# Two-layer decoder: chunked relative-bias attention, then forgetting attention

A Trainium2 kernel in Tile, and a series of changes to it. Each change is traced through the code, then its result is given.

The kernel runs 256 tokens through two attention layers, each handled as 16 groups of two heads, followed by output projections and a final norm. TensorE multiplies fp32 values split into `F32R` high and low parts. `Feed` loads weight blocks on the SP queue into three `raw` slots, splits them on ScalarE and VectorE, and keeps up to four split blocks ready. Attention for a group is a Python generator (`side_a`, `side_b`) whose pieces, from one `yield` to the next, are woven between the matmul blocks of later units by step tables such as `A_SECOND`. Large tensors share 16 slots of `big`, attention scratch lives in one-buffer tags of `att`, Tile supplies the semaphores, and from `g == 2` of layer A on `tc.manual_schedule()` keeps the written order.

## The reference

~~~python
import jax, jax.numpy as jnp
from jax import lax
import numpy as np
D_MODEL = 2048
BATCH = 1
SEQ = 256
DEPTH = 2
CHUNK = 64
EXPAND = 2
D_INNER = EXPAND * D_MODEL
HEAD_DIM = 128
N_HEADS = D_INNER // HEAD_DIM
N_LEFT_CHUNKS = 8
BAND = (N_LEFT_CHUNKS + 1) * CHUNK
REL_CLIP = 256
N_REL = 2 * REL_CLIP + 1
Q_BLOCK = 128
N_A_LAYERS = DEPTH // 2
N_B_LAYERS = DEPTH - N_A_LAYERS
EPS = 1e-6
NEG_INF = -1e30
kernel_name = "yoco_chunked_relbias_forgetting_attn"
def rms_norm(x, g):
    xf = x.astype(jnp.float32)
    y = xf * lax.rsqrt(jnp.mean(xf * xf, axis=-1, keepdims=True) + EPS)
    return (y * g.astype(jnp.float32)).astype(x.dtype)
def split_heads(t):
    return t.reshape(t.shape[0], t.shape[1], N_HEADS, HEAD_DIM)
def chunked_relbias_attention(q, k, v, rel_bias):
    b, s = q.shape[0], q.shape[1]
    n_chunks = s // CHUNK
    pad = N_LEFT_CHUNKS * CHUNK
    k_pad = jnp.pad(k, ((0, 0), (pad, 0), (0, 0), (0, 0)))
    v_pad = jnp.pad(v, ((0, 0), (pad, 0), (0, 0), (0, 0)))
    qi = jnp.arange(CHUNK)[:, None]
    kj = jnp.arange(BAND)[None, :]
    rel_idx = jnp.clip(pad + qi - kj, -REL_CLIP, REL_CLIP) + REL_CLIP
    bias = rel_bias.astype(jnp.float32)[:, rel_idx]
    scale = HEAD_DIM ** -0.5
    band_pos = jnp.arange(BAND)
    def one_chunk(c):
        start = c * CHUNK
        q_c = lax.dynamic_slice_in_dim(q, start, CHUNK, axis=1)
        k_c = lax.dynamic_slice_in_dim(k_pad, start, BAND, axis=1)
        v_c = lax.dynamic_slice_in_dim(v_pad, start, BAND, axis=1)
        sc = jnp.einsum('bqhd,bkhd->bhqk', q_c, k_c).astype(jnp.float32) * scale + bias
        valid = (start + band_pos) >= pad
        sc = jnp.where(valid[None, None, None, :], sc, NEG_INF)
        p = jax.nn.softmax(sc, axis=-1).astype(v.dtype)
        return jnp.einsum('bhqk,bkhd->bqhd', p, v_c)
    out = lax.map(one_chunk, jnp.arange(n_chunks))
    return jnp.moveaxis(out, 0, 1).reshape(b, s, N_HEADS, HEAD_DIM)
def forgetting_attention(q, k, v, cum_logf_h):
    s = q.shape[1]
    scale = HEAD_DIM ** -0.5
    outs = []
    for i in range(s // Q_BLOCK):
        q0 = i * Q_BLOCK
        end = q0 + Q_BLOCK
        q_b = q[:, q0:end]
        k_b = k[:, :end]
        v_b = v[:, :end]
        sc = jnp.einsum('bqhd,bkhd->bhqk', q_b, k_b).astype(jnp.float32) * scale
        decay = cum_logf_h[:, :, q0:end, None] - cum_logf_h[:, :, None, :end]
        causal = (q0 + jnp.arange(Q_BLOCK))[:, None] >= jnp.arange(end)[None, :]
        sc = jnp.where(causal[None, None], sc + decay, NEG_INF)
        p = jax.nn.softmax(sc, axis=-1).astype(v.dtype)
        outs.append(jnp.einsum('bhqk,bkhd->bqhd', p, v_b))
    return jnp.concatenate(outs, axis=1)
def setup_inputs(seed: int = 0) -> dict:
    key = jax.random.key(seed)
    ks = jax.random.split(key, 16)
    f32 = jnp.float32
    d_scale = D_MODEL ** -0.5
    out_scale = 0.5 * D_INNER ** -0.5
    x = jax.random.normal(ks[0], (BATCH, SEQ, D_MODEL), f32)
    a_norm = 1.0 + 0.02 * jax.random.normal(ks[1], (N_A_LAYERS, D_MODEL), f32)
    a_w_in = d_scale * jax.random.normal(ks[2], (N_A_LAYERS, D_MODEL, 4 * D_INNER), f32)
    a_rel_bias = 0.1 * jax.random.normal(ks[3], (N_A_LAYERS, N_HEADS, N_REL), f32)
    a_w_out = out_scale * jax.random.normal(ks[4], (N_A_LAYERS, D_INNER, D_MODEL), f32)
    kv_norm = 1.0 + 0.02 * jax.random.normal(ks[5], (D_MODEL,), f32)
    kv_w = d_scale * jax.random.normal(ks[6], (D_MODEL, 2 * D_INNER), f32)
    f_w = d_scale * jax.random.normal(ks[7], (D_MODEL, N_HEADS), f32)
    f_b = jnp.linspace(1.0, 5.0, N_HEADS, dtype=f32) + 0.1 * jax.random.normal(ks[8], (N_HEADS,), f32)
    b_norm = 1.0 + 0.02 * jax.random.normal(ks[9], (N_B_LAYERS, D_MODEL), f32)
    b_w_in = d_scale * jax.random.normal(ks[10], (N_B_LAYERS, D_MODEL, 2 * D_INNER), f32)
    b_w_out = out_scale * jax.random.normal(ks[11], (N_B_LAYERS, D_INNER, D_MODEL), f32)
    final_norm = 1.0 + 0.02 * jax.random.normal(ks[12], (D_MODEL,), f32)
    return {"x": x, "a_norm": a_norm, "a_w_in": a_w_in, "a_rel_bias": a_rel_bias,
            "a_w_out": a_w_out, "kv_norm": kv_norm, "kv_w": kv_w, "f_w": f_w,
            "f_b": f_b, "b_norm": b_norm, "b_w_in": b_w_in, "b_w_out": b_w_out,
            "final_norm": final_norm}
def reference(x, a_norm, a_w_in, a_rel_bias, a_w_out, kv_norm, kv_w, f_w, f_b,
              b_norm, b_w_in, b_w_out, final_norm):
    b, s, _ = x.shape
    k_sh = v_sh = cum_logf_h = None
    for layer in range(DEPTH):
        if layer < N_A_LAYERS:
            h = rms_norm(x, a_norm[layer])
            q, k, v, g = jnp.split(h @ a_w_in[layer], 4, axis=-1)
            o = chunked_relbias_attention(split_heads(q), split_heads(k), split_heads(v),
                                          a_rel_bias[layer]).reshape(b, s, D_INNER)
            x = x + (o * jax.nn.silu(g)) @ a_w_out[layer]
        else:
            if layer == N_A_LAYERS:
                h_kv = rms_norm(x, kv_norm)
                k_s, v_s = jnp.split(h_kv @ kv_w, 2, axis=-1)
                k_sh, v_sh = split_heads(k_s), split_heads(v_s)
                logf = jax.nn.log_sigmoid((h_kv @ f_w + f_b).astype(jnp.float32))
                cum_logf_h = jnp.transpose(jnp.cumsum(logf, axis=1), (0, 2, 1))
            lb = layer - N_A_LAYERS
            h = rms_norm(x, b_norm[lb])
            q, g = jnp.split(h @ b_w_in[lb], 2, axis=-1)
            o = forgetting_attention(split_heads(q), k_sh, v_sh, cum_logf_h).reshape(b, s, D_INNER)
            x = x + (o * jax.nn.silu(g)) @ b_w_out[lb]
    return rms_norm(x, final_norm)
_drawn_inputs = setup_inputs
def setup_inputs(seed=0):
    import zlib
    import numpy as np
    out = dict(_drawn_inputs(seed))
    spreads = {}
    factors = {'a_norm': 8.0,
     'a_rel_bias': 8.0,
     'kv_norm': 8.0,
     'f_w': 2.932,
     'b_norm': 8.0,
     'final_norm': 2.903}
    for name, (base, spread) in spreads.items():
        noise = np.random.default_rng([zlib.crc32(name.encode()), seed]).standard_normal(out[name].shape)
        drawn = base * np.exp(spread * noise) if base else spread * noise
        out[name] = __import__('jax').numpy.asarray(drawn.astype(out[name].dtype))
    for name, factor in factors.items():
        out[name] = (out[name] * factor).astype(out[name].dtype)
    return out
~~~

## The kernel

This version passes the check below.

~~~python
import numpy as np
from contextlib import ExitStack
import concourse.bass as bass
import concourse.tile as tile
from concourse import mybir
from concourse.masks import make_identity
from concourse._compat import with_exitstack
F32 = mybir.dt.float32
F32R = mybir.dt.float32r
BF16 = mybir.dt.bfloat16
AF = mybir.ActivationFunctionType
OP = mybir.AluOpType
AX = mybir.AxisListType
P = 128
S = 256
NT = S // P
D = 2048
DI = 4096
H = 32
DH = 128
CHUNK = 64
REL = 256
NREL = 2 * REL + 1
EPS = 1e-6
NEG = -1e30
SCALE = DH ** -0.5
KD = D // P
KI = DI // P
HG = 2
NG = H // HG
GC = HG * DH
UN = 512
KB = 2
IL = 2
HN = UN // IL
SQ = 32
NQ = P // SQ
RAW = 3
SPLIT = 4
DEPTH = 3
LATE = 8
SUM_STEPS = (7, 8)
EXTRA = 2
WOVEN = [(0, 0), (1, 0)] + [(0, b) for b in range(1, 8)]
KEPT = 5
BIG = 8
TERMS = 8
HEAT = 9
WAIT = 8
A_SECOND = {0: 2, 6: 1, 7: 2}
A_FIRST = {1: 2}
A_NEXT = {0: 1, 2: 99}
B_FIRST = {0: 1, 3: 1, 5: 1, 6: 2}
B_SECOND = {0: 1, 1: 1}
B_NEXT = {0: 1, 1: 99}
FORGET_STEPS = {0: 1, 2: 1, 6: 1, 7: 1}
def r32(ap):
    return ap.bitcast(F32)
def cols(v, j):
    return v[:, :, j].rearrange("p a n -> p n a")
@with_exitstack
def trunk(ctx, tc, x, x_t, gains, a_w_in, a_rel, a_w_out, kv_w, f_w, f_b, b_w_in, b_w_out, final_norm, out):
    nc = tc.nc
    pe, act, dve, pool, sp = nc.tensor, nc.scalar, nc.vector, nc.gpsimd, nc.sync
    const = ctx.enter_context(tc.tile_pool(name="const", bufs=1))
    big = ctx.enter_context(tc.tile_pool(name="big", bufs=16))
    stream = ctx.enter_context(tc.tile_pool(name="stream", bufs=3))
    att = ctx.enter_context(tc.tile_pool(name="att", bufs=1))
    small = ctx.enter_context(tc.tile_pool(name="small", bufs=2))
    ps_acc = ctx.enter_context(tc.tile_pool(name="ps_acc", bufs=4, space=bass.MemoryType.PSUM))
    ps_at = ctx.enter_context(tc.tile_pool(name="ps_at", bufs=4, space=bass.MemoryType.PSUM))
    dram = ctx.enter_context(tc.tile_pool(name="dram", bufs=1, space=bass.MemoryType.DRAM))
    def bank(name):
        return ps_at.tile([P, 512], F32, name=name, tag="at")
    def big_tile(shape, dt, name):
        return big.tile(shape, dt, name=name, tag="big")
    xf = x.rearrange("b (t p) d -> p (b t) d", p=P)
    of = out.rearrange("b (t p) d -> p (b t) d", p=P)
    ident = const.tile([P, P], F32, name="ident")
    make_identity(nc, ident)
    gain = const.tile([P, 3 * KD], F32, name="gain")
    act.dma_start(out=gain, in_=gains)
    def heat(n):
        z = const.tile([P, P + UN], BF16, name="zeros")
        dve.memset(z, 0.0)
        ps = bank("heat")
        for i in range(n):
            pe.matmul(ps, z[:, :P], z[:, P:], start=i == 0, stop=i == n - 1)
    heat(HEAT)
    GA, GKV, GB = 0, KD, 2 * KD
    power = const.tile([P, NT], F32, name="power")
    pool.memset(power, -0.5)
    ones = const.tile([P, 1], F32, name="ones")
    pool.memset(ones, 1.0)
    def rstd_of(ssq, name):
        v = small.tile([P, NT], F32, name=f"v_{name}", tag="rs_v")
        dve.tensor_scalar(v, ssq, 1.0 / D, EPS, op0=OP.mult, op1=OP.add)
        r = const.tile([P, NT], F32, name=f"rstd_{name}")
        pool.tensor_tensor(r, v, power, op=OP.pow)
        hr = const.tile([P, NT], F32, name=f"half_{name}")
        pool.tensor_scalar(hr, r, 0.5, None, op0=OP.mult)
        return r, hr
    class Stat:
        def __init__(self, name, n):
            self.hi = [big_tile([P, BIG, S], F32R, name=f"{name}h{i}") for i in range(n // BIG)]
            self.lo = [big_tile([P, BIG, S], F32R, name=f"{name}l{i}") for i in range(n // BIG)]
        def h(self, k):
            return self.hi[k // BIG][:, k % BIG, :]
        def l(self, k):
            return self.lo[k // BIG][:, k % BIG, :]
    def advance(side, n=1):
        if side is not None:
            for _ in range(n):
                next(side, None)
    def finish(side):
        advance(side, 99)
    def split_x1(src, k, like=lambda v: v):
        hi, lo = like(x1T.h(k)), like(x1T.l(k))
        act.activation(hi, src, AF.Copy)
        dve.tensor_sub(lo, src, r32(hi))
    def split_x(dst, src_ps, k, g0, by_dve=False):
        hi, lo = dst.h(k), dst.l(k)
        gk = gain[:, g0 + k:g0 + k + 1]
        if by_dve:
            dve.tensor_scalar(hi, src_ps, gk, None, op0=OP.mult)
        else:
            act.activation(hi, src_ps, AF.Copy, scale=gk)
        dve.scalar_tensor_tensor(lo, src_ps, gk, r32(hi), op0=OP.mult, op1=OP.subtract)
    def x_to_T(src, k0):
        banks = []
        for c in range(0, 4, 2):
            ps = bank(f"xT_{k0 + c}")
            for i in range(2):
                for t in range(NT):
                    pe.transpose(ps[:, i * S + t * P:i * S + (t + 1) * P],
                                 src[t][:, (c + i) * P:(c + i + 1) * P], ident)
            banks.append(ps)
        for c in range(4):
            split_x1(banks[c // 2][:, c % 2 * S:(c % 2 + 1) * S], k0 + c)
            yield
    def mm3(acc, lhs, k, ts, hi, lo, nk, begun):
        parts = [(lhs.h(k), hi), (lhs.h(k), lo), (lhs.l(k), hi)]
        steps = [(t, i) for t in ts for i in range(3)]
        if k < KB:
            steps = [(t, i) for i in (0, 2, 1) for t in ts]
        for t, i in steps:
            x, w = parts[i]
            pe.matmul(acc[t], x[:, t * P:(t + 1) * P], w,
                      start=t not in begun, stop=k == nk - 1 and i == 2)
            begun.add(t)
    class Feed:
        def __init__(self, todo):
            self.todo = iter(todo)
            self.ready, self.loaded = [], []
            self.also, self.early = {}, []
        def load(self, spec, b, first):
            if self.early:
                raw = self.early.pop(0)
            else:
                raw = stream.tile([P, IL, KB, HN], F32, name=f"{spec['name']}_raw{b}", tag="raw", bufs=RAW)
            for j in range(KB) if first else [slice(None)]:
                if first:
                    first(j)
                sp.dma_start(out=raw[:, :, j], in_=spec["w"][b][:, :, j])
            return raw
        def begin(self, first=None):
            spec, b = next(self.todo, (None, 0))
            if spec:
                load, *splits = self.also.get((spec["name"], b), (None, None, None))
                if load:
                    load()
                self.loaded.append((spec, b, self.load(spec, b, first), splits))
        def prepare(self, ahead=True, parts=(slice(None),)):
            if not self.loaded:
                self.begin()
            if not self.loaded:
                return
            spec, b, raw, (before, behind) = self.loaded.pop(0)
            if before:
                before()
            nm, h = spec["name"], b - (spec["nk"] // KB - spec["late"])
            if 0 <= h < spec["kept"]:
                both = big_tile([P, 2, IL, KB, HN], F32R, f"{nm}_keep{b}")
                hi, lo = both[:, 0], both[:, 1]
            else:
                hi = stream.tile([P, IL, KB, HN], F32R, name=f"{nm}_hi{b}", tag="hi", bufs=SPLIT)
                lo = stream.tile([P, IL, KB, HN], F32R, name=f"{nm}_lo{b}", tag="lo", bufs=SPLIT)
            if spec["g0"] is not None:
                for j in range(KB):
                    gk = gain[:, spec["g0"] + b * KB + j:][:, :1]
                    act.activation(hi[:, :, j], raw[:, :, j], AF.Copy, scale=gk)
                    dve.scalar_tensor_tensor(lo[:, :, j], raw[:, :, j], gk, r32(hi[:, :, j]),
                                             op0=OP.mult, op1=OP.subtract)
                parts = ()
            for j in parts:
                act.activation(hi[:, :, j], raw[:, :, j], AF.Copy)
                dve.tensor_sub(lo[:, :, j], raw[:, :, j], r32(hi[:, :, j]))
            if behind:
                behind()
            self.ready.append((hi, lo))
            if ahead:
                self.refill()
        def refill(self):
            while len(self.loaded) < RAW:
                n = len(self.loaded)
                self.begin()
                if len(self.loaded) == n:
                    break
        def fill(self):
            while len(self.ready) <= DEPTH:
                n = len(self.ready)
                self.prepare()
                if len(self.ready) == n:
                    break
        def get(self):
            self.fill()
            return self.ready.pop(0)
    def spec(name, w, nk, late=0, kept=0, g0=None):
        return dict(name=name, w=w, nk=nk, late=late, kept=kept, g0=g0)
    def whole(spec):
        return [(spec, b) for b in range(spec["nk"] // KB)]
    qkvg = []
    for g in range(NG):
        qkvg.append(spec(f"aqk{g}", a_w_in[2 * g], KD))
        qkvg.append(spec(f"avg{g}", a_w_in[2 * g + 1], KD))
    woven = [(qkvg[u], b) for u, b in WOVEN]
    todo = woven + [i for i in whole(qkvg[1]) if i not in woven]
    for sp_ in qkvg[2:]:
        todo += whole(sp_)
    ao = [spec(f"ao{u}", a_w_out[u], KI) for u in range(4)]
    for sp_ in ao:
        todo += whole(sp_)
    for g in range(NG):
        qkvg.append(spec(f"bqg{g}", b_w_in[g], KD, g0=GB))
        qkvg.append(spec(f"bkv{g}", kv_w[g], KD, g0=GKV))
    bo = [spec(f"bo{u}", b_w_out[u], KI, LATE if u == 3 else 0, KEPT if u == 3 else 0) for u in range(4)]
    for sp_ in qkvg[2 * NG:]:
        todo += whole(sp_)
    ao_order = [i for sp_ in ao for i in whole(sp_)]
    bo_order = [i for sp_ in bo for i in whole(sp_)]
    bo_order.insert(KI // KB + WAIT, bo_order.pop(KI // KB - 1))
    todo += bo_order
    feed = Feed(todo)
    order = iter(qkvg)
    class Unit:
        def __init__(self, lhs, sp_):
            self.lhs, self.nk, self.late = lhs, sp_["nk"], sp_["late"]
            self.acc = [ps_acc.tile([P, UN], F32, name=f"{sp_['name']}_acc{t}", tag="acc") for t in range(NT)]
            self.held, self.left, self.begun = [], self.nk // KB, set()
        def step(self, b):
            hi, lo = feed.get()
            hold = b >= self.nk // KB - self.late
            if hold:
                self.held.append((b, hi, lo))
            for j in range(KB):
                mm3(self.acc, self.lhs, b * KB + j, range(1 if hold else NT), cols(hi, j), cols(lo, j), self.nk,
                    self.begun)
            self.left -= 1
            if not self.left:
                for b, hi, lo in self.held:
                    for j in range(KB):
                        mm3(self.acc, self.lhs, b * KB + j, [1], cols(hi, j), cols(lo, j), self.nk, self.begun)
    def unit(lhs):
        yield from rest(Unit(lhs, next(order)))
    def rest(u):
        for b in range(u.nk // KB - u.left, u.nk // KB):
            u.step(b)
            yield u.acc
    def project(lhs, order, begun, closed, sides):
        units = {}
        for sp_, b in order:
            u = int(sp_["name"][-1])
            if u not in units:
                units[u] = Unit(lhs, sp_)
            units[u].step(b)
            begun(u, b)
            for side, steps in sides:
                if steps:
                    steps[0] -= 1
                    while steps and steps[0] <= 0:
                        next(side, None)
                        steps.pop(0)
            if not units[u].left:
                more = closed(u, units[u].acc)
                if more:
                    sides.append(more)
        for side, _ in sides:
            finish(side)
    def turn(src, n, name, queues=(pool,) * NQ, home=None):
        y, z = home or [att.tile([P, NQ, n, SQ], F32, name=name + i, tag=i) for i in "YZ"]
        dve.transpose(y, src.rearrange("p n (j u) -> p j n u", u=SQ))
        for i in range(NQ):
            for j in range(NQ):
                queues[j].dma_start(out=r32(z)[j * SQ:(j + 1) * SQ, i],
                                    in_=y[i * SQ:(i + 1) * SQ, j])
        return r32(z)
    def evac_scaled(acc, c0, c1, rs, dst):
        for t in range(NT):
            act.activation(dst[:, t], acc[t][:, c0:c1], AF.Copy, scale=rs[:, t:t + 1])
    def split_pairs(many):
        out = []
        for srcs, tag in many:
            nt = srcs[0].shape[1]
            out.append([att.tile([P, len(srcs), nt * P], F32R, name=f"{tag}{x}", tag=f"{tag}{x}") for x in "hl"])
        for k in range(len(many[0][0])):
            for (srcs, _), (hi, lo) in zip(many, out):
                h, l = (v[:, k].rearrange("p (t i u) -> p t i u", t=srcs[k].shape[1], u=SQ) for v in (hi, lo))
                act.activation(h, srcs[k], AF.Copy)
                dve.tensor_sub(l, srcs[k], r32(h))
        return out
    def split(srcs, tag):
        return split_pairs([(srcs, tag)])[0]
    def dot3(out_, a, b, start=True, stop=True):
        pe.matmul(out_, a[0], b[0], start=start, stop=False)
        pe.matmul(out_, a[0], b[1], start=False, stop=False)
        pe.matmul(out_, a[1], b[0], start=False, stop=stop)
    def attention(g, biases, qk, vg, half, ocat, queues=(pool,) * NQ, home=None):
        z = turn(qk.rearrange("p t (c d) -> p (t c) d", d=DH), NT * 2 * HG, "qk", queues, home)
        qkT = z.rearrange("p i (t c) u -> p c t i u", t=NT)
        yield
        bias1, bias0 = biases()
        yield
        (kh, kl), (qh, ql) = split_pairs([([qkT[:, HG + i] for i in range(HG)], "wide"),
                                          ([qkT[:, i, 1:] for i in range(HG)], "q1")])
        q0 = att.tile([P, HG, P], F32, name="q0", tag="oT")
        act.activation(q0.rearrange("p h (i u) -> p h i u", u=SQ),
                       qkT[:, :HG, 0], AF.Copy)
        yield
        s1p = bank("s1p")[:, :].rearrange("p (i s) -> p i s", i=HG)
        s0p = bank("s0p")[:, :HG * P].rearrange("p (i s) -> p i s", i=HG)
        for i in range(HG):
            dot3(s1p[:, i], (qh[:, i], ql[:, i]), (kh[:, i], kl[:, i]))
        for i in range(HG):
            pe.matmul(s0p[:, i], q0[:, i], qkT[:, HG + i, 0], start=True, stop=True)
        NB = 1 + NT
        sg = att.tile([P, HG * NB + NT * HG, P], F32, name="sg", tag="R")
        sv = sg[:, :HG * NB].rearrange("p (i c) k -> p i (c k)", i=HG)
        nm = small.tile([P, NT, HG], F32, name="nm")
        sm = small.tile([P, NT, HG], F32, name="sm")
        for t, sp_, s_, bias in ((1, s1p, sv[:, :, P:], bias1), (0, s0p, sv[:, :, :P], bias0)):
            dve.scalar_tensor_tensor(s_, sp_, SCALE, bias, op0=OP.mult, op1=OP.add)
            dve.tensor_reduce(nm[:, t], s_, axis=AX.X, op=OP.max, negate=True)
            for i in range(HG):
                act.activation(s_[:, i], s_[:, i], AF.Exp, bias=nm[:, t, i:i + 1],
                               accum_out=sm[:, t, i:i + 1])
            if t:
                yield
        yield
        c = small.tile([P, NT, HG], F32, name="csc")
        dve.reciprocal(c, sm)
        dve.tensor_mul(c, c, half[:, :, None].to_broadcast([P, NT, HG]))
        (vh, vl, v1), gs = vg()
        for t in range(NT):
            for i in range(HG):
                act.activation(sg[:, HG * NB + t * HG + i], gs[:, t, i * DH:(i + 1) * DH], AF.Copy,
                               scale=c[:, t, i:i + 1])
        yield
        z = turn(sg, HG * NB + NT * HG, "sg")
        pT = z[:, :, :HG * NB].rearrange("p i (h c) u -> p h c i u", h=HG)
        gT = z[:, :, HG * NB:].rearrange("p i (t h) u -> p h t i u", t=NT)
        yield
        ph, pl = split([pT[:, i, :NT] for i in range(HG)], "wide")
        yield
        op = bank("op").rearrange("p (i s) -> p i s", i=HG)
        for i in range(HG):
            cols = slice(i * DH, (i + 1) * DH)
            dot3(op[:, i], (vh[:, cols], vl[:, cols]), (ph[:, i], pl[:, i]), i == 0, False)
        for i in range(HG):
            pe.matmul(op[:, i, P:], v1[:, i * DH:(i + 1) * DH], pT[:, i, NT], start=False, stop=i == HG - 1)
        yield
        oT = att.tile([P, HG, S], F32, name="oT", tag="oT")
        for i in range(HG):
            dve.tensor_mul(*(v[:, i].rearrange("p (t i u) -> p t i u", t=NT, u=SQ) for v in (oT, op)), gT[:, i])
        h0 = g * HG
        hi = ocat.hi[h0 // BIG][:, h0 % BIG:h0 % BIG + HG, :]
        lo = ocat.lo[h0 // BIG][:, h0 % BIG:h0 % BIG + HG, :]
        act.activation(hi, oT, AF.Copy)
        dve.tensor_sub(lo, oT, r32(hi))
        yield
    def v_split(acc, c0, rs):
        hi = att.tile([P, GC], F32R, name="vh")
        lo = att.tile([P, GC], F32R, name="vl")
        v1 = att.tile([P, GC], F32, name="v1")
        src = acc[0][:, c0:c0 + GC]
        act.activation(hi, src, AF.Copy, scale=rs[:, 0:1])
        dve.scalar_tensor_tensor(lo, src, rs[:, 0:1], r32(hi), op0=OP.mult, op1=OP.subtract)
        act.activation(v1, acc[1][:, c0:c0 + GC], AF.Copy, scale=rs[:, 1:2])
        return hi, lo, v1
    def rows(n, name):
        return att.tile([P, NT, n], F32, name=name, tag="R")
    def gate_from(acc, c0, half):
        gs = att.tile([P, NT, GC], F32, name="gs")
        for t in range(NT):
            th = gs[:, t]
            act.activation(th, acc[t][:, c0:c0 + GC], AF.Tanh, scale=half[:, t:t + 1])
            dve.scalar_tensor_tensor(gs[:, t], th, 1.0, acc[t][:, c0:c0 + GC], op0=OP.add, op1=OP.mult)
        return gs
    first = [big_tile([P, 2, IL, KB, HN], F32, name=f"first{i}") for i in range(2)]
    feed.early += [first[i][:, j] for i in range(2) for j in range(2)]
    sq = [big_tile([P, BIG, S], F32, name="sq0"), first[1].rearrange("p r a j n -> p (r a j) n")]
    turned = big_tile([P, 2, NQ, 2 * HG * NT, SQ], F32, name="turned")
    home = [turned[:, i] for i in range(2)]
    xT = Stat("xT", KD)
    xr, homes = {}, iter(["wideh", "tb", "widel", "oT", "gs", "R", "Y", "Z", "wideh"])
    def load_xT(k0, k1):
        xr[k0] = att.tile([P, k1 - k0, S], F32, name=f"xr{k0}", tag=next(homes))
        sp.dma_start(out=xr[k0], in_=x_t[:, k0:k1])
    def split_xT(k0, k1, by_dve=False):
        for k in range(k0, k1):
            split_x(xT, xr[k0][:, k - k0], k, GA, by_dve=by_dve)
    def square(k0, k1):
        act.activation(sq[k0 // BIG][:, k0 % BIG:k0 % BIG + k1 - k0], xr[k0], AF.Square)
    def norm_a():
        for v in sq:
            for k in (0, 4):
                dve.tensor_add(v[:, k:k + 2], v[:, k:k + 2], v[:, k + 2:k + 4])
            dve.tensor_add(v[:, :2], v[:, :2], v[:, 4:6])
            dve.tensor_add(v[:, 0], v[:, 0], v[:, 1])
            yield
        ps = bank("ssq")
        for t in range(NT):
            for i in (1, 0):
                pe.matmul(ps[:, t:t + 1], sq[i][:, 0, t * P:(t + 1) * P], ones, start=i == 1, stop=i == 0)
        rs.extend(rstd_of(ps[:, :NT], "a"))
        yield
    def halves():
        for j in range(KB):
            split_xT(j, j + 1, not j)
            yield j
    for i in range(1, KD // KB):
        feed.also[qkvg[0]["name"], i] = (lambda k=i * KB: load_xT(k, k + KB),
                                         lambda k=i * KB: split_xT(k, k + KB),
                                         lambda k=i * KB: square(k, k + KB))
    feed.also[qkvg[0]["name"], 0] = (None, None, lambda: [square(j, j + 1) for j in range(KB)])
    load_xT(0, 1)
    feed.begin(lambda j: load_xT(1, 2) if j else None)
    feed.prepare(False, halves())
    for i in range(2 * EXTRA - 1):
        feed.begin(None if i else lambda j: None)
        feed.prepare(False, range(KB))
    for _ in range(RAW):
        feed.begin()
    oA = Stat("oA", KI)
    def side_a(g, accs):
        tb = att.tile([P, HG, S], F32, name="tb", tag="tb")
        for lo_, hi_, c0 in ((0, CHUNK, CHUNK), (CHUNK, P, 0)):
            sp.dma_start(out=tb[lo_:hi_, :, c0:], in_=bass.AP(
                tensor=a_rel.tensor, offset=a_rel.offset + g * HG * NREL + REL + 1 - P + lo_ + c0,
                ap=[[1, hi_ - lo_], [NREL, HG], [1, S - c0]]))
        def biases():
            pool.memset(tb[:CHUNK, :, :CHUNK], NEG)
            return tb[:, :, ::-1], tb[:, :, P - 1::-1]
        qk = rows(UN, "qk")
        evac_scaled(accs["qk"], 0, UN, rsA, qk)
        yield
        def vg():
            return accs["v"], accs["g"]
        yield from attention(g, biases, qk, vg, halfA, oA, (pool, pool, pool, act), home)
    def close_vg(accs):
        accs["v"] = v_split(accs["vg"], 0, rsA)
        accs["g"] = gate_from(accs["vg"], GC, halfA)
    def drive(gen, side, steps, hooks={}, old=None, old_steps={}):
        acc = None
        for i, acc in enumerate(gen):
            advance(old, old_steps.get(i, 0))
            advance(side, steps.get(i, 0))
            if i in hooks:
                hooks[i]()
        return acc
    def woven_units():
        us = [Unit(xT, next(order)) for _ in range(2)]
        norm = norm_a()
        for i, (u, b) in enumerate(WOVEN):
            us[u].step(b)
            if i in SUM_STEPS:
                next(norm)
        finish(norm)
        return us
    rs, prev = [], None
    for g in range(NG):
        if g == 2:
            ctx.enter_context(tc.manual_schedule())
        accs = {}
        if g:
            accs["qk"] = drive(unit(xT), prev, A_FIRST)
            vg = unit(xT)
        else:
            first, second = woven_units()
            rsA, halfA = rs
            accs["qk"], vg = first.acc, rest(second)
        old, prev = prev, side_a(g, accs)
        advance(prev)
        accs["vg"] = drive(vg, prev, A_SECOND, {}, old, A_NEXT)
        close_vg(accs)
    x1d = dram.tile([P, NT, D], F32, name="x1d")
    ssq1 = const.tile([P, NT, 4], F32, name="ssq1")
    x1T = Stat("x1T", KD)
    def x1_to_T(xin, u):
        z = turn(xin.rearrange("p t (c d) -> p (t c) d", d=P), NT * 4, "xin")
        xinT = z.rearrange("p i (t c) u -> p c t i u", t=NT)
        yield
        for i in range(4):
            for t in range(NT):
                split_x1(xinT[:, i, t], u * 4 + i,
                         lambda v: v[:, t * P:(t + 1) * P].rearrange("p (i u) -> p i u", u=SQ))
            yield
    xins = {}
    def load_xin(src, u):
        xins[u] = att.tile([P, NT, UN], F32, name="xin", tag="R")
        sp.dma_start(out=xins[u], in_=src[:, :, u * UN:(u + 1) * UN])
    last = []
    fw = big_tile([P, KD, H], F32, name="fw")
    fwp = big_tile([P, KD, 2, H], F32R, name="fwp")
    fb = const.tile([P, H], F32, name="fb")
    def load_forget():
        sp.dma_start(out=fw, in_=f_w.rearrange("(k p) h -> p k h", p=P))
        sp.dma_start(out=fb, in_=bass.AP(tensor=f_b.tensor, offset=f_b.offset, ap=[[0, P], [1, H]]))
    def split_forget():
        dve.tensor_mul(fw, fw, gain[:, GKV:GKV + KD][:, :, None].to_broadcast([P, KD, H]))
        act.activation(fwp[:, :, 0], fw, AF.Copy)
        dve.tensor_sub(fwp[:, :, 1], fw, r32(fwp[:, :, 0]))
    def ao_begun(u, b):
        if b == 11:
            load_xin(xf, u)
        if u == 3 and b == 2:
            load_forget()
        if u == 3 and b == 7:
            split_forget()
    def ao_closed(u, acc):
        cs, xin = slice(u * UN, (u + 1) * UN), xins.pop(u)
        for t in range(NT):
            dve.tensor_add(xin[:, t], acc[t], xin[:, t])
            sp.dma_start(out=x1d[:, t, cs], in_=xin[:, t])
        more = x1_to_T(xin, u) if u < 3 else x_to_T([xin[:, t] for t in range(NT)], u * 4)
        if u < 3:
            next(more)
        for t in range(NT):
            act.activation(att.tile([P, UN], F32, name="junk", tag="tb"), xin[:, t], AF.Square,
                           accum_out=ssq1[:, t, u:u + 1])
        if u < 3:
            return more, [8, 1, 1, 1]
        last.append(more)
    project(oA, ao_order, ao_begun, ao_closed, [(prev, [1, 1, 7, 2, 1])])
    tot1 = const.tile([P, NT], F32, name="tot1")
    dve.tensor_reduce(tot1, ssq1, axis=AX.X, op=OP.add)
    rsB, halfB = rstd_of(tot1, "b")
    cum = const.tile([P, NT, H], F32, name="cum")
    cumd = dram.tile([H, S], F32, name="cumd")
    def forget():
        zp = bank("zp")[:2 * H, :S]
        for k in range(KD):
            both = fwp[:, k].rearrange("p a h -> p (a h)")
            pe.matmul(zp, both, x1T.h(k), start=k == 0, stop=False)
            pe.matmul(zp, both, x1T.l(k), start=False, stop=k == KD - 1)
        cTs = const.tile([2 * H, S], F32, name="cTs")
        act.activation(cTs, zp, AF.Copy)
        zT = cTs[:H]
        yield
        ps = bank("fps")
        for t in range(NT):
            pe.transpose(ps[:, t * 2 * H:(t + 1) * 2 * H], cTs[:, t * P:(t + 1) * P], ident[:2 * H, :2 * H])
        n = NT * H
        wt = att.tile([P, 6, n], F32, name="f_work", tag="tb")
        w = {nm: wt[:, i] for i, nm in enumerate(("z", "a", "e", "s", "s2", "q"))}
        w["l"] = const.tile([P, n], F32, name="f_l")
        parts = ps[:, :2 * n].rearrange("p (t a h) -> p a t h", t=NT, h=H)
        high = w["a"].rearrange("p (t h) -> p t h", t=NT)
        dve.tensor_copy(high, parts[:, 0])
        dve.tensor_add(high, high, parts[:, 1])
        for t in range(NT):
            dve.scalar_tensor_tensor(w["z"][:, t * H:(t + 1) * H], w["a"][:, t * H:(t + 1) * H],
                                     rsB[:, t:t + 1], fb, op0=OP.mult, op1=OP.add)
        dve.scalar_tensor_tensor(w["a"], w["z"], -1.0, w["z"], op0=OP.mult, op1=OP.max)
        act.activation(w["e"], w["a"], AF.Exp, scale=-1.0)
        dve.tensor_scalar(w["s2"], w["e"], 2.0, None, op0=OP.add)
        dve.reciprocal(w["s"], w["s2"])
        dve.tensor_mul(w["s"], w["s"], w["e"])
        dve.tensor_mul(w["s2"], w["s"], w["s"])
        dve.tensor_scalar(w["q"], w["s2"], 1.0 / (2 * TERMS + 1), None, op0=OP.mult)
        for i in range(TERMS - 1, 0, -1):
            dve.scalar_tensor_tensor(w["q"], w["q"], 1.0 / (2 * i + 1), w["s2"], op0=OP.add, op1=OP.mult)
        dve.scalar_tensor_tensor(w["q"], w["q"], 1.0, w["s"], op0=OP.add, op1=OP.mult)
        dve.tensor_scalar(w["a"], w["z"], 0.0, None, op0=OP.min)
        dve.scalar_tensor_tensor(w["l"], w["q"], -2.0, w["a"], op0=OP.mult, op1=OP.add)
        yield
        triu = att.tile([P, P], F32, name="triu", tag="vh")
        pool.memset(triu, 1.0)
        pool.affine_select(out=triu, in_=triu, compare_op=OP.is_ge, fill=0.0, base=0,
                           pattern=[[1, P]], channel_multiplier=-1)
        full = att.tile([P, P], F32, name="full", tag="vl")
        pool.memset(full, 1.0)
        cp = bank("cp")
        for t in range(NT):
            for c in range(t + 1):
                pe.matmul(cp[:, t * H:(t + 1) * H], triu if c == t else full, w["l"][:, c * H:(c + 1) * H],
                          start=c == 0, stop=c == t)
        dve.tensor_copy(cum, cp[:, :n].rearrange("p (t h) -> p t h", t=NT))
        yield
        cT = bank("cT")
        for t in range(NT):
            pe.transpose(cT[:H, t * P:(t + 1) * P], cum[:, t], ident)
        dve.tensor_copy(zT, cT[:H, :S])
        sp.dma_start(out=cumd, in_=zT)
        yield
    oB = Stat("oB", KI)
    def side_b(g, accs):
        cb = att.tile([P, HG, S], F32, name="cb", tag="tb")
        sp.dma_start(out=cb, in_=bass.AP(tensor=cumd.tensor, offset=cumd.offset + g * HG * S,
                                           ap=[[0, P], [S, HG], [1, S]]))
        def biases():
            d0 = att.tile([P, HG, P], F32, name="d0")
            for i in range(HG):
                h = g * HG + i
                act.activation(d0[:, i], cb[:, i, :P], AF.Identity, bias=cum[:, 0, h:h + 1], scale=-1.0)
                act.activation(cb[:, i], cb[:, i], AF.Identity, bias=cum[:, 1, h:h + 1], scale=-1.0)
            for ap in (cb[:, :, P:], d0):
                pool.affine_select(out=ap, in_=ap, compare_op=OP.is_ge, fill=NEG, base=0,
                                   pattern=[[0, HG], [-1, P]], channel_multiplier=1)
            return cb, d0
        qk, gs = accs["q"]
        kv = accs["kv"]
        evac_scaled(kv, 0, GC, rsB, qk[:, :, GC:])
        rest_of = attention(g, biases, qk, lambda: (v, gs), halfB, oB, home=home)
        yield
        next(rest_of)
        yield
        v = v_split(kv, GC, rsB)
        next(rest_of)
        yield
        yield from rest_of
    def open_b(accs):
        qk, qg = rows(UN, "qk"), accs["qg"]
        evac_scaled(qg, 0, GC, rsB, qk[:, :, :GC])
        accs["q"] = qk, gate_from(qg, GC, halfB)
    old = prev = None
    fg = forget()
    for g in range(NG):
        accs = {}
        accs["qg"] = drive(unit(x1T), prev if g else last[0], B_FIRST if g else {0: 99}, {}, old, B_NEXT)
        accs["kv"] = drive(unit(x1T), prev if g else fg, B_SECOND if g else FORGET_STEPS, {2: lambda: open_b(accs)})
        old, prev = prev, side_b(g, accs)
        advance(prev)
    gfin = big_tile([P, D], F32, name="gfin")
    ssq2 = const.tile([P, NT, 4], F32, name="ssq2")
    xg = [big_tile([P, D], F32, name=f"xg{t}") for t in range(NT)]
    def residual(acc, xin, u, t):
        cs = slice(u * UN, (u + 1) * UN)
        dve.tensor_add(xin[:, t], acc[t], xin[:, t])
        act.activation(att.tile([P, UN], F32, name="junk", tag="tb"), xin[:, t], AF.Square,
                       accum_out=ssq2[:, t, u:u + 1])
        dve.scalar_tensor_tensor(xg[t][:, cs], xin[:, t], -0.5, gfin[:, cs], op0=OP.mult, op1=OP.mult)
    part = const.tile([P, NT], F32, name="part")
    def norm_head():
        dve.tensor_reduce(part, ssq2[:, :, :3], axis=AX.X, op=OP.add)
        dve.tensor_scalar(part, part, 1.0 / D, EPS, op0=OP.mult, op1=OP.add)
    def finish_tile(t):
        w = small.tile([P, 5], F32, name=f"fin{t}", tag="fin")
        v, sd, y, e, r = (w[:, i:i + 1] for i in range(5))
        dve.tensor_scalar(v, ssq2[:, t, 3:4], 1.0 / D, part[:, t:t + 1], op0=OP.mult, op1=OP.add)
        act.activation(sd, ssq2[:, t, 3:4], AF.Sqrt, bias=part[:, t:t + 1], scale=1.0 / D)
        dve.reciprocal(y, sd)
        dve.scalar_tensor_tensor(e, y, v, y, op0=OP.mult, op1=OP.mult)
        dve.scalar_tensor_tensor(r, e, -3.0, y, op0=OP.add, op1=OP.mult)
        for u in range(4):
            cs = slice(u * UN, (u + 1) * UN)
            if u % 2:
                act.activation(xg[t][:, cs], xg[t][:, cs], AF.Copy, scale=r)
            else:
                dve.tensor_scalar(xg[t][:, cs], xg[t][:, cs], r, None, op0=OP.mult)
            (act if u % 2 else sp).dma_start(out=of[:, t, cs], in_=xg[t][:, cs])
    def bo_begun(u, b):
        if (u, b) == (0, 4):
            sp.dma_start(out=gfin, in_=bass.AP(tensor=final_norm.tensor, offset=final_norm.offset,
                                               ap=[[0, P], [1, D]]))
        if b == (11 if u else 14):
            load_xin(x1d, u)
    def bo_closed(u, acc):
        xin = xins.pop(u)
        for t in range(NT):
            residual(acc, xin, u, t)
            if u == 2 and t == 1:
                norm_head()
            if u == 3:
                finish_tile(t)
    project(oB, bo_order, bo_begun, bo_closed, [(old, [1, 1, 0]), (prev, [1, 3, 2, 1, 0, 2, 0, 7, 2, 1])])
_INS = ["x", "x_t", "gains", "a_w_in", "a_rel_bias", "a_w_out", "kv_w", "f_w", "f_b", "b_w_in", "b_w_out",
        "final_norm"]
def _units(w, starts):
    k = w.shape[0] // P
    out = []
    for parts in starts:
        n = UN // len(parts)
        cols = np.concatenate([w[:, c:c + n] for c in parts], axis=1)
        out.append(cols.reshape(k // KB, KB, P, HN, IL).transpose(0, 2, 4, 1, 3))
    return np.ascontiguousarray(np.stack(out))
def kernel(**inputs):
    import concourse.bacc as bacc
    from concourse.bass_utils import run_bass_kernel_spmd
    given = {n: np.asarray(a) for n, a in inputs.items()}
    for name in ("a_norm", "a_w_in", "a_rel_bias", "a_w_out", "b_norm", "b_w_in", "b_w_out"):
        given[name] = given[name].reshape(given[name].shape[1:])
    norms = np.stack([given[n].reshape(KD, P) for n in ("a_norm", "kv_norm", "b_norm")])
    given["gains"] = norms.transpose(2, 0, 1).reshape(P, 3 * KD)
    given["x_t"] = given["x"].reshape(S, KD, P).transpose(2, 1, 0)
    pairs = [[i * DI + g * GC, (i + 1) * DI + g * GC] for g in range(NG) for i in (0, 2)]
    given["a_w_in"] = _units(given["a_w_in"], pairs)
    for name in ("kv_w", "b_w_in"):
        given[name] = _units(given[name], pairs[::2])
    for name in ("a_w_out", "b_w_out"):
        given[name] = _units(given[name], [[u * UN] for u in range(4)])
    nc = bacc.Bacc("TRN2", target_bir_lowering=False, num_devices=1)
    arrays, args = {}, []
    for name in _INS:
        a = np.ascontiguousarray(given[name])
        arrays[f"in_{name}"] = a
        args.append(nc.dram_tensor(f"in_{name}", a.shape, mybir.dt.from_np(a.dtype), kind="ExternalInput").ap())
    o = nc.dram_tensor("out_0", (1, S, D), F32, kind="ExternalOutput").ap()
    with tile.TileContext(nc) as tc:
        trunk(tc, *args, o)
    r = run_bass_kernel_spmd(nc, [arrays], core_ids=[0])
    return r.results[0]["out_0"]
~~~

## The check

Each version is built for the chip and then run in the instruction-level simulator with its race detector on. The run must end, and the outputs must be finite and agree with the reference within bounds. A version can fail by a data race (a PSUM bank conflict among them), a semaphore race, a deadlock, NaN or inf, wrong values, a read of memory that it has not written, or a refusal by the build. The simulator fills memory that was never written with NaN and refuses most reads of bytes that still belong to an earlier tile. Tile gives a tile its slot at its first write; tiles of one tag take their slots in the order in which the code first writes them, while other ready work may be reordered; a deadlock over slots is found when the kernel is built.

## Change 1, to the kernel above

~~~diff
--- before.py
+++ after.py
@@ -478,7 +478,7 @@
         return us
     rs, prev = [], None
     for g in range(NG):
-        if g == 2:
+        if g == 1:
             ctx.enter_context(tc.manual_schedule())
         accs = {}
         if g:
~~~

The change enters `tc.manual_schedule()` one head group earlier, at `g == 1`, so the second group of layer A is also issued in the written order. Two things are to be checked: whether each one-buffer `att` tag that group 1 rewrites, such as `tb` and `R`, has its earlier readers written before that rewrite, and whether group 0's unfinished `side_a` work crosses the new boundary with its dependencies kept.

The first piece of group 1's `side_a` writes `tb` and then, through `rows(UN, "qk")`, a tile of tag `R`. For group 0 the second unit was `rest(second)`. `WOVEN` had already stepped its block 0, so `drive` ran only seven steps and the entry `7: 2` of `A_SECOND` never fired. Group 0 left its iteration after piece 4 of 11, and `A_FIRST = {1: 2}` adds pieces 5 and 6. These read `tb` for the last time, so `tb` is free. `R` is still held by group 0's `sg`.

Group 0's piece 7 (gate copies into `sg`) and piece 8 (`turn` of `sg`) are written only later, by `A_NEXT = {0: 1, 2: 99}`. In written order ScalarE meets group 1's `evac_scaled` first, which waits for the one `R` slot. That slot needs `dve.transpose` of `sg`, which needs piece 7's `act.activation` copies, queued behind `evac_scaled`. The split of `avg1` block 3 is queued there too, so the three `raw` slots stay full and block 6's load also waits. The circle is closed.

Verdict: it deadlocks.

Result: the version deadlocked.

~~~text
DeadlockException: Deadlock detected!
Tile qk_738 (needed by I-739, InstActivation from kernel.py::299) is waiting for a slot of tag 'R' of pool 'att' (bufs=1); all of that tag's slots are held by sg_616.
Tile avg1_raw6_747 (needed by I-748, InstDMACopy from kernel.py::164) is waiting for a slot of tag 'raw' of pool 'stream' (bufs=3); all of that tag's slots are held by avg1_raw3_685, avg1_raw4_703, avg1_raw5_721.
If the tiles on a line above must be live at the same time, raise bufs= for their tag or give some of them another tag.
  line 718, in kernel: with tile.TileContext(nc) as tc:
~~~

## Change 2, to the kernel above

~~~diff
--- before.py
+++ after.py
@@ -87,6 +87,7 @@
         for i in range(n):
             pe.matmul(ps, z[:, :P], z[:, P:], start=i == 0, stop=i == n - 1)
     heat(HEAT)
+    ctx.enter_context(tc.manual_schedule())
     GA, GKV, GB = 0, KD, 2 * KD
     power = const.tile([P, NT], F32, name="power")
     pool.memset(power, -0.5)
@@ -478,8 +479,8 @@
         return us
     rs, prev = [], None
     for g in range(NG):
-        if g == 2:
-            ctx.enter_context(tc.manual_schedule())
+        if g == 1:
+            pass
         accs = {}
         if g:
             accs["qk"] = drive(unit(xT), prev, A_FIRST)
@@ -634,6 +635,7 @@
         accs["q"] = qk, gate_from(qg, GC, halfB)
     old = prev = None
     fg = forget()
+    ctx.enter_context(tc.manual_schedule())
     for g in range(NG):
         accs = {}
         accs["qg"] = drive(unit(x1T), prev if g else last[0], B_FIRST if g else {0: 99}, {}, old, B_NEXT)
~~~

The change enters `tc.manual_schedule()` right after `heat(HEAT)`, drops the entry at `g == 2`, and enters it again before the layer B loop. Two things are to be checked: whether the opening's loads, splits and squares, in written order, never wait for a slot or value released further down the same queue, and whether `tc.manual_schedule()` may be entered again while the first entry is open.

`homes` names `wideh` twice, for `xr0` and `xr14`. The split and square of `xr0` are written in the first `feed.prepare`, and `xr14` is loaded with block 7 of `aqk0`. `sq[1]` reuses `first[1]`, which held raw blocks 1 and 2; both are split before the squares of k = 8 and up write it. The opening holds in written order. The second entry stands below layer A, whose order the first entry alone sets.

What decides is the step from group 0 to group 1 of layer A. `rest(second)` has seven blocks left, so `A_SECOND` spends `0: 2` and `6: 1` but not `7: 2`. With `A_FIRST`, group 0 has written six of its 11 pieces when group 1's `evac_scaled` writes `qk` in tag `R`. The one slot of `R` belongs to `sg`. Its gate copies on ScalarE (piece 7) and its `dve.transpose` (piece 8) come later, through `A_NEXT`. ScalarE stops at `evac_scaled`, piece 7 sits behind it, and `sg` is never released. The `avg1` splits stop there too, so blocks 3 to 5 keep all three `raw` slots and block 6 cannot load.

Verdict: it deadlocks.

Result: the version deadlocked.

~~~text
DeadlockException: Deadlock detected!
Tile qk_738 (needed by I-739, InstActivation from kernel.py::300) is waiting for a slot of tag 'R' of pool 'att' (bufs=1); all of that tag's slots are held by sg_616.
Tile avg1_raw6_747 (needed by I-748, InstDMACopy from kernel.py::165) is waiting for a slot of tag 'raw' of pool 'stream' (bufs=3); all of that tag's slots are held by avg1_raw3_685, avg1_raw4_703, avg1_raw5_721.
If the tiles on a line above must be live at the same time, raise bufs= for their tag or give some of them another tag.
  line 720, in kernel: with tile.TileContext(nc) as tc:
~~~

## Change 3, to the kernel above

~~~diff
--- before.py
+++ after.py
@@ -641,6 +641,7 @@
         old, prev = prev, side_b(g, accs)
         advance(prev)
     gfin = big_tile([P, D], F32, name="gfin")
+    sp.dma_start(out=gfin, in_=bass.AP(tensor=final_norm.tensor, offset=final_norm.offset, ap=[[0, P], [1, D]]))
     ssq2 = const.tile([P, NT, 4], F32, name="ssq2")
     xg = [big_tile([P, D], F32, name=f"xg{t}") for t in range(NT)]
     def residual(acc, xin, u, t):
@@ -669,9 +670,6 @@
                 dve.tensor_scalar(xg[t][:, cs], xg[t][:, cs], r, None, op0=OP.mult)
             (act if u % 2 else sp).dma_start(out=of[:, t, cs], in_=xg[t][:, cs])
     def bo_begun(u, b):
-        if (u, b) == (0, 4):
-            sp.dma_start(out=gfin, in_=bass.AP(tensor=final_norm.tensor, offset=final_norm.offset,
-                                               ap=[[0, P], [1, D]]))
         if b == (11 if u else 14):
             load_xin(x1d, u)
     def bo_closed(u, acc):
@@ -682,7 +680,7 @@
                 norm_head()
             if u == 3:
                 finish_tile(t)
-    project(oB, bo_order, bo_begun, bo_closed, [(old, [1, 1, 0]), (prev, [1, 3, 2, 1, 0, 2, 0, 7, 2, 1])])
+    project(oB, bo_order, bo_begun, bo_closed, [(old, [1, 1, 0]), (prev, [4, 2, 1, 1, 1, 7, 2, 1])])
 _INS = ["x", "x_t", "gains", "a_w_in", "a_rel_bias", "a_w_out", "kv_w", "f_w", "f_b", "b_w_in", "b_w_out",
         "final_norm"]
 def _units(w, starts):
~~~

The change loads `gfin` right after its `big_tile` call instead of inside `bo_begun`, and gives `project` a shorter step list for the last `side_b`. Two things are to be checked: whether a `big` slot can come free for `gfin` at its earlier first write, and whether the last group's pieces of `oB` are written before the first `bo` matmul that reads them.

At the new load the live `big` tiles are four of `x1T`, eight of `oB` and `turned`, 13 of 16 slots. The last readers of `first0`, `first1`, `sq0`, `xT`, `oA`, `fw` and `fwp` are all written above. `gfin` gets a slot.

`side_b` has 11 pieces, and `advance(prev)` runs one, so the last group has 10 left. `project` runs one `next(side, None)` per list entry. `[4, 2, 1, 1, 1, 7, 2, 1]` has eight entries, spent after steps 4, 6, 7, 8, 9, 16, 18 and 19, and they end with piece 9, the `split` of `pT`. Pieces 10 and 11, the `op` matmuls and the writes of `hi` and `lo`, are left to `finish(side)` after the loop.

`bo_order` puts block 15 of `bo0` at index 24, so it is step 25. It covers k = 30 and 31, and `mm3` takes `lhs.h(30)`, plane 6 of `oBh3`. Only group 15 writes that plane. The matmul reads bytes that still belong to the slot's earlier tile, and a chip would also multiply stale data.

Verdict: it reads memory that it has not written, or goes out of bounds.

Result: the version read memory that it had not written, or went out of bounds.

~~~text
RuntimeError: Attempt to read data for sbuf tensor oBh3_8093 (id: 1361) accessed memory that's potentially conflicting with
  - oAh2_177 (line 76, id: 39)
~~~

## Change 4, to the kernel above

~~~diff
--- before.py
+++ after.py
@@ -478,8 +478,8 @@
         return us
     rs, prev = [], None
     for g in range(NG):
-        if g == 2:
-            ctx.enter_context(tc.manual_schedule())
+        if g == 1:
+            pass
         accs = {}
         if g:
             accs["qk"] = drive(unit(xT), prev, A_FIRST)
~~~

The change replaces the entry into `tc.manual_schedule()` with a `pass`, so Tile's own scheduler orders the whole kernel. Two things are to be checked: whether tiles sharing the slots of `big`, `att` and the PSUM pools can still all be placed without a cyclic wait when ready work is reordered, and whether the reads of `cumd` and `x1d` stay ordered behind the DMAs that write them.

Tiles of one tag are first written in written order, so the earliest instruction not yet issued can lack a slot only where a tile with later users holds it. Layer A fills the 16 `big` slots: `first0`, `first1`, `sq0`, `turned`, four of `xT`, eight of `oA`. `x1T`, `fw` and `fwp` take six of the seven that end with it. The close needs eight of `oB`, `gfin`, two `xg` and five kept blocks, 16 again. Four `acc` banks serve two units, and a new one of the four `at` banks finds at most two others with later users.

In `att`, group 1's `qk` takes `R` ahead of pieces 7 and 8 of group 0, which still use `sg`. Those pieces need `gs`, `sm` and tags `Y` and `Z`, nothing of group 1, so they are ready and may go first. No circle forms.

`cumd` is stored in `forget`'s fourth piece, written before `side_b(0)` loads `cb` through `cumd.tensor`. `x1d` is stored in `ao_closed`, before `load_xin(x1d, u)`. Both are tiles of `dram`, so each load waits for its store's completion semaphore, the order the Trainium skill's page "DMA: Bandwidth & Descriptors" asks for.

Verdict: it passes the check.

Result: the version passed the check.

## Change 5, on top of change 4

~~~diff
--- before.py
+++ after.py
@@ -509,8 +509,9 @@
         xins[u] = att.tile([P, NT, UN], F32, name="xin", tag="R")
         sp.dma_start(out=xins[u], in_=src[:, :, u * UN:(u + 1) * UN])
     last = []
-    fw = big_tile([P, KD, H], F32, name="fw")
-    fwp = big_tile([P, KD, 2, H], F32R, name="fwp")
+    forgets = big_tile([P, 3, KD, H], F32, name="forgets")
+    fw, fwp = forgets[:, 0], forgets[:, 1:].rearrange("p a k h -> p (a k h)").rearrange(
+        "p (k a h) -> p k a h", a=2, h=H)
     fb = const.tile([P, H], F32, name="fb")
     def load_forget():
         sp.dma_start(out=fw, in_=f_w.rearrange("(k p) h -> p k h", p=P))
~~~

The change puts `fw` and `fwp` into one `F32` tile, `forgets`, and makes `fwp` a reshaped view of its last two thirds. Two things are to be checked: whether `pe.matmul` in `forget` may take `fwp` at its new dtype beside the `F32R` tiles of `x1T`, and whether the view gives each `k` its high and low columns apart from `fw`.

`forgets` is allocated with `F32`, and slicing and `rearrange` keep that dtype, so `fwp` is now `F32`. The tiles of `x1T` come from `Stat`, which allocates `F32R`. In `forget`, `both` is `fwp[:, k]` flattened, and `pe.matmul(zp, both, x1T.h(k), start=k == 0, stop=False)` receives an `F32` stationary operand beside an `F32R` moving one. `mm3` and `dot3` use `F32R` on both sides, while `q0` with `qkT` and `v1` with `pT` use `F32` on both. A matmul with a 32-bit float operand requires the same dtype on the other side, and nothing converts `both` on the way. The first such call, at k = 0, is refused while the kernel is built.

The view itself holds. Its 2 x 16 x 32 = 1024 elements are regrouped so that plane k takes elements 64k to 64k + 63, high columns first. `fw` covers elements 0 to 511 of the tile and `fwp` 512 to 1535, 6 KiB inside an 8 KiB slot. The dtype alone decides.

Verdict: the build refuses it.

Result: the version was refused by the build.

~~~text
AssertionError: matmul: lhsT has dtype dt.float32 and rhs dt.float32r; when either input is float32 or float32r both must have the same dtype (the compiler back end fails NEFF generation with NCC_IBIR034 "Mixing of 32-bit and non-32-bit Matmult inputs not supported"); tensor_copy one operand into a tile of the other's dtype
  line 641, in trunk: accs["kv"] = drive(unit(x1T), prev if g else fg, B_SECOND if g else FORGET_STEPS, {2: lambda: open_b(accs)})
  line 466, in drive: advance(side, steps.get(i, 0))
  line 114, in advance: next(side, None)
  line 554, in forget: pe.matmul(zp, both, x1T.h(k), start=k == 0, stop=False)
~~~

## Change 6, on top of change 4

~~~diff
--- before.py
+++ after.py
@@ -634,6 +634,7 @@
         accs["q"] = qk, gate_from(qg, GC, halfB)
     old = prev = None
     fg = forget()
+    ctx.enter_context(tc.manual_schedule())
     for g in range(NG):
         accs = {}
         accs["qg"] = drive(unit(x1T), prev if g else last[0], B_FIRST if g else {0: 99}, {}, old, B_NEXT)
@@ -641,6 +642,7 @@
         old, prev = prev, side_b(g, accs)
         advance(prev)
     gfin = big_tile([P, D], F32, name="gfin")
+    sp.dma_start(out=gfin, in_=bass.AP(tensor=final_norm.tensor, offset=final_norm.offset, ap=[[0, P], [1, D]]))
     ssq2 = const.tile([P, NT, 4], F32, name="ssq2")
     xg = [big_tile([P, D], F32, name=f"xg{t}") for t in range(NT)]
     def residual(acc, xin, u, t):
@@ -669,9 +671,6 @@
                 dve.tensor_scalar(xg[t][:, cs], xg[t][:, cs], r, None, op0=OP.mult)
             (act if u % 2 else sp).dma_start(out=of[:, t, cs], in_=xg[t][:, cs])
     def bo_begun(u, b):
-        if (u, b) == (0, 4):
-            sp.dma_start(out=gfin, in_=bass.AP(tensor=final_norm.tensor, offset=final_norm.offset,
-                                               ap=[[0, P], [1, D]]))
         if b == (11 if u else 14):
             load_xin(x1d, u)
     def bo_closed(u, acc):
@@ -682,7 +681,7 @@
                 norm_head()
             if u == 3:
                 finish_tile(t)
-    project(oB, bo_order, bo_begun, bo_closed, [(old, [1, 1, 0]), (prev, [1, 3, 2, 1, 0, 2, 0, 7, 2, 1])])
+    project(oB, bo_order, bo_begun, bo_closed, [(old, [1, 1, 0]), (prev, [4, 2, 1, 1, 1, 7, 2, 1])])
 _INS = ["x", "x_t", "gains", "a_w_in", "a_rel_bias", "a_w_out", "kv_w", "f_w", "f_b", "b_w_in", "b_w_out",
         "final_norm"]
 def _units(w, starts):
~~~

The change enters `tc.manual_schedule()` before the layer B loop, loads `gfin` right after its `big_tile` call, and shortens the last `side_b`'s step list in `project`. Two things are to be checked: whether that generator writes the last group's part of `oB` before any `bo` matmul reads it, and whether the written order from the B loop onward lets every slot, `gfin`'s included, come free.

`advance(prev)` runs piece 1 of the last `side_b`, which has 11. `project` runs one piece per list entry, and `[4, 2, 1, 1, 1, 7, 2, 1]` holds eight, so pieces 2 to 9 follow steps 4, 6, 7, 8, 9, 16, 18 and 19. Piece 11, which writes `hi` and `lo` for heads 30 and 31, is left to `finish(side)` below the loop. `bo_order` makes block 15 of `bo0` step 25, and its first matmul takes `lhs.h(30)`, plane 6 of `oBh3`. No instruction written before it writes that plane.

Slots do come free. In the loop `B_SECOND` turns `sg` at `i` = 1, before `open_b` rewrites `R` at `i` = 2. `gfin` meets 13 live `big` tiles of 16: `x1T`, `oB`, `turned`. At step 15 `load_xin(x1d, u)` waits for `sg`, turned after step 18; the feed has already asked for the blocks through step 21, so VectorE reaches that turn. No circle closes, and step 25 reads bytes that still belong to an earlier tile, stale data on a chip too.

Verdict: it reads memory that it has not written, or goes out of bounds.

Result: the version read memory that it had not written, or went out of bounds.

~~~text
RuntimeError: Attempt to read data for sbuf tensor oBh3_8091 (id: 1361) accessed memory that's potentially conflicting with
  - oAh2_177 (line 76, id: 39)
~~~
